# FFN Winograd products: weight sums formed by accumulating DMA with a sign-flipped scheme, early first products for four groups, reordered norms and output tail

A Trainium2 kernel in Tile, reviewed for correctness before it was run.

## The reference

~~~python
import jax, jax.numpy as jnp
from jax import lax
import numpy as np
D_MODEL = 2048
BATCH = 1
SEQ = 512
DEPTH = 1
N_HEADS_MLA = 8
Q_LORA_RANK = 512
KV_LORA_RANK = 512
QK_NOPE_DIM = 128
QK_ROPE_DIM = 64
QK_HEAD_DIM = QK_NOPE_DIM + QK_ROPE_DIM
V_HEAD_DIM = 128
MLA_WIDTH = N_HEADS_MLA * V_HEAD_DIM
N_HEADS_SB = 8
SB_HEAD_DIM = 128
SB_WIDTH = N_HEADS_SB * SB_HEAD_DIM
D_FF = -(-8 * D_MODEL // (3 * 256)) * 256
D_IN = Q_LORA_RANK + KV_LORA_RANK + QK_ROPE_DIM + 3 * SB_WIDTH + 2 * D_MODEL
Q_BLOCK = 128
ROPE_THETA = 10000.0
EPS = 1e-6
kernel_name = "hybrid_mla_stickbreaking_gated_block"
def _rms(x, g):
    xf = x.astype(jnp.float32)
    y = xf * lax.rsqrt(jnp.mean(xf * xf, axis=-1, keepdims=True) + EPS)
    return (y * g.astype(jnp.float32)).astype(x.dtype)
def _rope(x, pos):
    half = x.shape[-1] // 2
    freqs = ROPE_THETA ** (-jnp.arange(half, dtype=jnp.float32) / half)
    ang = pos.astype(jnp.float32)[..., None] * freqs
    cos = jnp.cos(ang)[:, :, None, :]
    sin = jnp.sin(ang)[:, :, None, :]
    xf = x.astype(jnp.float32)
    x1, x2 = xf[..., :half], xf[..., half:]
    return jnp.concatenate([x1 * cos - x2 * sin, x1 * sin + x2 * cos], axis=-1).astype(x.dtype)
def _mla_attention(q, k, v):
    S = q.shape[2]
    scale = QK_HEAD_DIM ** -0.5
    outs = []
    for i in range(S // Q_BLOCK):
        end = (i + 1) * Q_BLOCK
        qb = q[:, :, i * Q_BLOCK:end]
        s = jnp.einsum('bhqd,bhkd->bhqk', qb, k[:, :, :end]).astype(jnp.float32) * scale
        qi = i * Q_BLOCK + jnp.arange(Q_BLOCK)
        ki = jnp.arange(end)
        s = jnp.where(ki[None, :] <= qi[:, None], s, -jnp.inf)
        p = jax.nn.softmax(s, axis=-1).astype(v.dtype)
        outs.append(jnp.einsum('bhqk,bhkd->bhqd', p, v[:, :, :end]))
    return jnp.concatenate(outs, axis=2)
def _stick_breaking(q, k, v):
    S = q.shape[2]
    scale = SB_HEAD_DIM ** -0.5
    outs = []
    for i in range(S // Q_BLOCK):
        end = (i + 1) * Q_BLOCK
        qb = q[:, :, i * Q_BLOCK:end]
        z = jnp.einsum('bhqd,bhkd->bhqk', qb, k[:, :, :end]).astype(jnp.float32) * scale
        qi = i * Q_BLOCK + jnp.arange(Q_BLOCK)
        ki = jnp.arange(end)
        mask = ki[None, :] < qi[:, None]
        log_beta = jax.nn.log_sigmoid(z)
        log_one_minus = jnp.where(mask, jax.nn.log_sigmoid(-z), 0.0)
        tail = lax.cumsum(log_one_minus, axis=3, reverse=True) - log_one_minus
        a = jnp.where(mask, jnp.exp(log_beta + tail), 0.0).astype(v.dtype)
        outs.append(jnp.einsum('bhqk,bhkd->bhqd', a, v[:, :, :end]))
    return jnp.concatenate(outs, axis=2)
def _layer(x, c_act, pos, w_ada, b_ada, g_norm1, g_norm2, w_in, g_q_latent, g_kv_latent,
           w_uq, w_ukv, g_q_head, g_k_head, w_proj_mla, w_proj_sb, w_out, w_ffn_in, w_ffn_out):
    B, S, _ = x.shape
    ada = (c_act @ w_ada + b_ada)[:, None, :]
    sh1, sc1, gt1, sh2, sc2, gt2 = jnp.split(ada, 6, axis=-1)
    h = _rms(x, g_norm1) * (1 + sc1) + sh1
    proj = h @ w_in
    offs = np.cumsum([Q_LORA_RANK, KV_LORA_RANK, QK_ROPE_DIM, SB_WIDTH, SB_WIDTH, SB_WIDTH, D_MODEL])
    c_q, c_kv, k_pe, q_sb, k_sb, v_sb, gl_a, gl_b = jnp.split(proj, [int(o) for o in offs], axis=-1)
    q = (_rms(c_q, g_q_latent) @ w_uq).reshape(B, S, N_HEADS_MLA, QK_HEAD_DIM)
    kv = (_rms(c_kv, g_kv_latent) @ w_ukv).reshape(B, S, N_HEADS_MLA, QK_NOPE_DIM + V_HEAD_DIM)
    k_nope, v = kv[..., :QK_NOPE_DIM], kv[..., QK_NOPE_DIM:]
    k_pe_h = jnp.broadcast_to(k_pe[:, :, None, :], (B, S, N_HEADS_MLA, QK_ROPE_DIM))
    k = jnp.concatenate([k_nope, k_pe_h], axis=-1)
    q = _rms(q, g_q_head)
    k = _rms(k, g_k_head)
    q = jnp.concatenate([q[..., :QK_NOPE_DIM], _rope(q[..., QK_NOPE_DIM:], pos)], axis=-1)
    k = jnp.concatenate([k[..., :QK_NOPE_DIM], _rope(k[..., QK_NOPE_DIM:], pos)], axis=-1)
    y_a = _mla_attention(q.transpose(0, 2, 1, 3), k.transpose(0, 2, 1, 3), v.transpose(0, 2, 1, 3))
    y_a = y_a.transpose(0, 2, 1, 3).reshape(B, S, MLA_WIDTH)
    to_heads = lambda t: t.reshape(B, S, N_HEADS_SB, SB_HEAD_DIM).transpose(0, 2, 1, 3)
    y_b = _stick_breaking(to_heads(q_sb), to_heads(k_sb), to_heads(v_sb))
    y_b = y_b.transpose(0, 2, 1, 3).reshape(B, S, SB_WIDTH)
    merged = jax.nn.sigmoid(gl_a) * (y_a @ w_proj_mla) + jax.nn.sigmoid(gl_b) * (y_b @ w_proj_sb)
    x = x + gt1 * (merged @ w_out)
    h2 = _rms(x, g_norm2) * (1 + sc2) + sh2
    gate, up = jnp.split(h2 @ w_ffn_in, 2, axis=-1)
    x = x + gt2 * ((jax.nn.silu(gate) * up) @ w_ffn_out)
    return x
def setup_inputs(seed: int = 0) -> dict:
    key = jax.random.key(seed)
    ks = jax.random.split(key, 24)
    f32 = jnp.float32
    def nrm(k, shape, fan_in):
        return jax.random.normal(k, shape, f32) * (fan_in ** -0.5)
    def gain(k, n):
        return 1.0 + 0.02 * jax.random.normal(k, (DEPTH, n), f32)
    x = jax.random.normal(ks[0], (BATCH, SEQ, D_MODEL), f32)
    c = jax.random.normal(ks[1], (BATCH, D_MODEL), f32)
    offset = jax.random.randint(ks[2], (BATCH, 1), 0, 1024, dtype=jnp.int32)
    positions = offset + jnp.arange(SEQ, dtype=jnp.int32)[None, :]
    return {
        "x": x,
        "c": c,
        "positions": positions,
        "w_ada": nrm(ks[3], (DEPTH, D_MODEL, 6 * D_MODEL), D_MODEL),
        "b_ada": 0.02 * jax.random.normal(ks[4], (DEPTH, 6 * D_MODEL), f32),
        "g_norm1": gain(ks[5], D_MODEL),
        "g_norm2": gain(ks[6], D_MODEL),
        "w_in": nrm(ks[7], (DEPTH, D_MODEL, D_IN), D_MODEL),
        "g_q_latent": gain(ks[8], Q_LORA_RANK),
        "g_kv_latent": gain(ks[9], KV_LORA_RANK),
        "w_uq": nrm(ks[10], (DEPTH, Q_LORA_RANK, N_HEADS_MLA * QK_HEAD_DIM), Q_LORA_RANK),
        "w_ukv": nrm(ks[11], (DEPTH, KV_LORA_RANK, N_HEADS_MLA * (QK_NOPE_DIM + V_HEAD_DIM)), KV_LORA_RANK),
        "g_q_head": gain(ks[12], QK_HEAD_DIM),
        "g_k_head": gain(ks[13], QK_HEAD_DIM),
        "w_proj_mla": nrm(ks[14], (DEPTH, MLA_WIDTH, D_MODEL), MLA_WIDTH),
        "w_proj_sb": nrm(ks[15], (DEPTH, SB_WIDTH, D_MODEL), SB_WIDTH),
        "w_out": nrm(ks[16], (DEPTH, D_MODEL, D_MODEL), D_MODEL),
        "w_ffn_in": nrm(ks[17], (DEPTH, D_MODEL, 2 * D_FF), D_MODEL),
        "w_ffn_out": nrm(ks[18], (DEPTH, D_FF, D_MODEL), D_FF),
    }
def reference(x, c, positions, w_ada, b_ada, g_norm1, g_norm2, w_in, g_q_latent, g_kv_latent,
              w_uq, w_ukv, g_q_head, g_k_head, w_proj_mla, w_proj_sb, w_out, w_ffn_in, w_ffn_out):
    c_act = jax.nn.silu(c)
    for l in range(DEPTH):
        x = _layer(x, c_act, positions, w_ada[l], b_ada[l], g_norm1[l], g_norm2[l], w_in[l],
                   g_q_latent[l], g_kv_latent[l], w_uq[l], w_ukv[l], g_q_head[l], g_k_head[l],
                   w_proj_mla[l], w_proj_sb[l], w_out[l], w_ffn_in[l], w_ffn_out[l])
    return x
_drawn_inputs = setup_inputs
def setup_inputs(seed=0):
    import zlib
    import numpy as np
    out = dict(_drawn_inputs(seed))
    spreads = {}
    factors = {'g_norm1': 6.739,
     'g_norm2': 4.083,
     'g_q_latent': 8.0,
     'g_kv_latent': 8.0,
     'g_q_head': 8.0,
     'g_k_head': 8.0}
    for name, (base, spread) in spreads.items():
        noise = np.random.default_rng([zlib.crc32(name.encode()), seed]).standard_normal(out[name].shape)
        drawn = base * np.exp(spread * noise) if base else spread * noise
        out[name] = __import__('jax').numpy.asarray(drawn.astype(out[name].dtype))
    for name, factor in factors.items():
        out[name] = (out[name] * factor).astype(out[name].dtype)
    return out
~~~

## The kernel before

This version passed the check below.

Parts that the change does not touch are left out, as marked.

~~~python
import math
from contextlib import ExitStack
import numpy as np
import concourse.bass as bass
import concourse.tile as tile
from concourse import mybir
from concourse._compat import with_exitstack
F32 = mybir.dt.float32
F32R = mybir.dt.float32r
BF16 = mybir.dt.bfloat16
I32 = mybir.dt.int32
AF = mybir.ActivationFunctionType
ALU = mybir.AluOpType
P = 128
T = 512
NT = T // P
D = 2048
KD = D // P
LAT = 512
KL = LAT // P
H = 8
DFF = 5632
FT = DFF // P
FG = FT // 4
EPS = 1e-6
SC_MLA = 192 ** -0.5
SC_SB = 128 ** -0.5
NEG = -1.0e30
NE = 12
NF = 20
HSTEP = 2
GF = (1, 1)
C_B = 0
C_G1 = 96
C_G2 = 112
C_GQL = 128
C_GKVL = 132
C_GQN = 136
C_GKN = 137
C_GQR = 138
C_GKR = 139
NCOL = 140
TWO_PI = 2.0 * math.pi
# ... lines 44 to 46 left out
MAGIC = 1.5 * 2 ** 23
# ... lines 48 to 58 left out
class Ordered:
    def __init__(self, tc, engine):
        self.tc, self.engine, self.on = tc, engine, False
    def __getattr__(self, name):
        f = getattr(self.engine, name)
        def call(*a, **kw):
            ins = f(*a, **kw)
            return self.tc.keep_in_program_order(ins) if self.on else ins
        return call
@with_exitstack
def kernel_body(
# ... lines 70 to 87 left out
    w_ff2: bass.AP,
    outT: bass.AP,
):
    nc = tc.nc
    vec, act, pe = Ordered(tc, nc.vector), Ordered(tc, nc.scalar), Ordered(tc, nc.tensor)
    cp = ctx.enter_context(tc.tile_pool(name="cp", bufs=1))
    tp = ctx.enter_context(tc.tile_pool(name="tp", bufs=68))
    sp = ctx.enter_context(tc.tile_pool(name="sp", bufs=4))
    wp = ctx.enter_context(tc.tile_pool(name="wp", bufs=3))
    rp_cm = tc.tile_pool(name="rp", bufs=4)
    rp = rp_cm.__enter__()
    ep_cm = tc.tile_pool(name="ep", bufs=1)
    ep = ep_cm.__enter__()
    dp = ctx.enter_context(tc.tile_pool(name="dp", bufs=1, space=bass.MemoryType.DRAM))
    pp = ctx.enter_context(tc.tile_pool(name="pp", bufs=1, space=bass.MemoryType.PSUM))
    uid = [0]
    def nm(s):
        uid[0] += 1
        return f"{s}_{uid[0]}"
    def t2(name, dtype=F32, w=T):
        return tp.tile([P, w], dtype, tag="t2", name=nm(name))
    gpark = [dp.tile([P, T], F32, name=f"gpark_{g}") for g in range(NE + NF)]
    ypark = [dp.tile([P, T], F32, name=f"ypark_{g}") for g in range(H)]
    xpark = [dp.tile([P, T], F32, name=f"xpark_{g}") for g in range(KD)]
    onesw = ep.tile([P, T], F32, name="onesw")
    nc.gpsimd.memset(onesw, 1.0)
    PSB = {"mm": 3, "s": 2, "t": 2, "y": 1}
    def ps(tag, w=T):
        return pp.tile([P, w], F32, tag=tag, name=nm("ps_" + tag), bufs=PSB[tag])
    def small(name, w):
        return sp.tile([P, w], F32, tag="sm8" if w <= 8 else "sm", name=nm(name), bufs=24)
    cols = cp.tile([P, NCOL], F32, name="cols")
    nc.scalar.dma_start(cols, cols_d)
    consts = cp.tile([P, 2 * P + 2], F32, name="consts")
# ... lines 122 to 126 left out
    ones = cp.tile([P, P], F32, name="ones")
    vec.memset(ones, 1.0)
    onesr = cp.tile([P, P], F32R, name="onesr")
    vec.tensor_copy(onesr, ones)
    swapr = cp.tile([P, P], F32R, name="swapr")
    vec.tensor_copy(swapr, swap)
    eps_c = cp.tile([P, 1], F32, name="eps_c")
    vec.memset(eps_c, EPS)
    hpi_c = cp.tile([P, 1], F32, name="hpi_c")
    vec.memset(hpi_c, math.pi / 2)
    identb = cp.tile([P, P], BF16, name="identb")
    vec.tensor_copy(identb, ident)
    zerob = cp.tile([P, P], BF16, name="zerob")
    vec.memset(zerob, 0.0)
    maskb = cp.tile([P, P], BF16, name="maskb")
    nc.gpsimd.affine_select(maskb, zerob, pattern=[[-1, P]], compare_op=ALU.is_ge, fill=NEG,
                            base=0, channel_multiplier=1)
    def col(i, n=1):
        return cols[:, i:i + n]
    def sync_dma(dst, src):
        tc.keep_in_program_order(nc.sync.dma_start(dst, src))
    def load(src, w=2048):
        raw = rp.tile([P, w], F32, tag="raw", name=nm("raw"))
        sync_dma(raw, src)
        return raw
    def split_w(raw, a, b):
        hi = wp.tile([P, b - a], F32R, tag="whi", name=nm("whi"), bufs=3)
        lo = wp.tile([P, b - a], F32R, tag="wlo", name=nm("wlo"), bufs=3)
        act.copy(hi, raw[:, a:b])
        vec.tensor_tensor(lo, raw[:, a:b], hi.bitcast(F32), ALU.subtract)
        return hi, lo
    def split_t(src, name):
        hi = t2(name + "h", F32R)
        lo = t2(name + "l", F32R)
        act.copy(hi, src)
        vec.tensor_tensor(lo, src, hi.bitcast(F32), ALU.subtract)
        return hi, lo
    def mm3(out, a, b, start, stop, **kw):
        (ah, al), (bh, bl) = a, b
        pe.matmul(out, ah, bl, start=start, stop=False, **kw)
        pe.matmul(out, ah, bh, start=False, stop=False, **kw)
        pe.matmul(out, al, bh, start=False, stop=stop, **kw)
    def sl(pair, a, b):
        return pair[0][:, a:b], pair[1][:, a:b]
# ... lines 171 to 175 left out
    def fetch(s):
        fn, src, w, a, b = s
        if chunk_now[0] is not src:
            chunk_now[0], chunk_now[1] = src, load(src, w)
        return split_w(chunk_now[1], a, b)
    ahead = {}
    todo = []
    def pull():
        if todo:
            k = todo.pop(0)
            ahead[k] = fetch(steps[k])
    def run_steps():
        todo.extend(i for i, s in enumerate(steps) if s[1] is not None)
        for i, s in enumerate(steps):
            if s[1] is None:
                s[0]()
                continue
            if i not in ahead:
                pull()
            if s[0] not in pulls_itself and not ahead.keys() - {i}:
                pull()
            s[0](ahead.pop(i))
    cb = ep.tile([P, D], F32, name="cb")
    cps = []
    ctags = ("mm", "mm", "mm", "s")
    for i in range(D // T):
        cr = t2("crow")[0:1, :]
        nc.scalar.dma_start(cr, c_d[:, i * T:(i + 1) * T])
        act.activation(cr, cr, AF.Silu)
        o = ps(ctags[i])
        pe.matmul(o, ones[0:1, :], cr, start=True, stop=True)
        cps.append(o)
    ada = {k: cp.tile([P, KD], F32, name="ada_" + k) for k in ("gs1", "sh1", "gt1", "gs2", "sh2", "gt2")}
    ADA = {"sh1": 0, "gs1": 1, "gt1": 2, "sh2": 3, "gs2": 4, "gt2": 5}
    def ada_tile(name, j, src):
        ada_part(name, j, src)
        if name[:2] == "gs":
            dst = ada[name][:, j:j + 1]
            g = col((C_G1 if name == "gs1" else C_G2) + j)
            vec.scalar_tensor_tensor(dst, dst, 1.0, g, ALU.add, ALU.mult)
    def ada_part(name, j, src):
        raw = load(src)
        dst = ada[name][:, j:j + 1]
        tc.keep_in_program_order(nc.vector.tensor_tensor_reduce(
            raw, raw, cb, 1.0, col(C_B + 16 * ADA[name] + j), ALU.mult, ALU.add, dst))
    ada_left = [(n, j) for n in ("gt1", "gs2", "sh2", "gt2") for j in range(KD)]
    def ada_step():
        if ada_left:
            n, j = ada_left.pop(0)
            ada_tile(n, j, w_ada[ADA[n] * KD + j])
    xt = []
    for k in range(KD):
        t = t2("xt")
        sync_dma(t, xT[k * P:(k + 1) * P, :])
        xt.append(t)
    def rsqrt_cols(ms, n, w):
# ... lines 232 to 240 left out
    def diag_cols(r, c0):
        out = []
        rh, rl = small("rh", 4), small("rl", 4)
        vec.tensor_copy(rh.bitcast(F32R), r[:, c0:c0 + 4])
        vec.tensor_tensor(rl, r[:, c0:c0 + 4], rh, ALU.subtract)
        for part in (rh, rl):
            dg = t2("diag", F32R)
# ... lines 248 to 251 left out
    def row_of(o, dg):
        pe.matmul(o, onesr, dg[0], start=True, stop=False)
        pe.matmul(o, onesr, dg[1], start=False, stop=True)
    def colsum(o, sq, first=True, last=True):
        for t in range(NT):
            pe.matmul(o[:, t:t + 1], sq[:, t * P:(t + 1) * P], ones[:, 0:1],
# ... lines 258 to 343 left out
    h = []
    def make_h(k, early=False):
        if k:
            ada_tile("gs1", k, w_ada[1 * KD + k])
# ... lines 348 to 362 left out
    LTAG = ("t", "t", "s", "s", "mm", "mm", "mm", "y")
# ... lines 364 to 489 left out
    gqk = cp.tile([P, 1], F32, name="gqk")
# ... lines 491 to 660 left out
    for hh in range(H):
# ... lines 662 to 670 left out
        else:
            sw = 1024 if last else 1536
        src = mla_chunk(sw)
        hd.v = vpair
# ... lines 675 to 678 left out
        step(qk, src, sw, 0, 1024)
        if prev is not None:
            step(lambda prev=prev: (att_av(prev, 0), att_av(prev, 1)))
        step(lambda hd=hd: mla_norm(hd))
        gate_fill(1)
        if hd.j == 0:
# ... lines 685 to 687 left out
            step(v_part, src, sw, 1024, 2048)
        elif not last:
            step(mla_rope_q, src, sw, 1024, 1536)
        else:
            gate_fill(1)
        step(lambda hd=hd: (mla_s(hd, 0), mla_s(hd, 1)))
# ... lines 694 to 699 left out
        if hd.j == 0:
            step(lambda hd=hd: hd.v.__setitem__(1, mla_v(st["wv"], 1)))
        else:
            gate_fill(1)
            if not last:
                step(mla_rope_fin)
        step(lambda hd=hd: att_t(hd, 0))
        gate_fill(1)
        step(lambda hd=hd: att_t(hd, 1))
    if st.get("fhalf", 0):
        gate_fill(1)
    bgtail = heads[-1]
    step(lambda: bgq.append(lambda hd=bgtail: (att_av(hd, 0), att_av(hd, 1))))
    def sb_s(hd, i):
        n = (i + 1) * P
        nn = max(n, 256)
        s = ps("s")
        qs = slice(i * P, (i + 1) * P)
        mm3(s[:, 0:nn], (hd.q[0][:, qs], hd.q[1][:, qs]), sl(hd.k, 0, nn), True, True)
        a, u = t2("sa"), t2("su")
        act.activation(a[:, 0:n], s[:, 0:n], AF.Sigmoid, scale=SC_SB)
        act.activation(u[:, 0:n], s[:, 0:n], AF.Sigmoid, scale=-SC_SB)
        dg = slice(i * P, n)
        nc.gpsimd.affine_select(a[:, dg], a[:, dg], pattern=[[-1, P]], compare_op=ALU.is_gt, fill=0.0,
                                base=0, channel_multiplier=1)
        nc.gpsimd.affine_select(u[:, dg], u[:, dg], pattern=[[-1, P]], compare_op=ALU.is_gt, fill=1.0,
                                base=0, channel_multiplier=1)
        vec.tensor_tensor_scan(u[:, 0:n][:, ::-1], u[:, 0:n][:, ::-1], onesw[:, 0:n], 1.0,
                                     ALU.mult, ALU.min)
        vec.tensor_tensor(a[:, 0:n - 1], a[:, 0:n - 1], u[:, 1:n], ALU.mult)
        hd.p[i] = a
# ... lines 731 to 745 left out
    def sb_qk(hd, nme, half, w):
        if half == 0:
            st["sbp"] = ps("mm")
        dense(st["sbp"], h, 8, 8 * half, KD, w)
        if half == 1:
            setattr(hd, nme, split_t(st.pop("sbp"), "sb" + nme))
        sgap()
    def sb_v(hd, c, w):
        if c == 0:
            st["vb"] = [ps("mm"), ps("mm")]
        for t in range(NT):
            for kk in range(4):
                k = 4 * c + kk
                mm3(st["vb"][t // 2][:, (t % 2) * 256:(t % 2 + 1) * 256], sl(h[k], t * P, (t + 1) * P),
                    sl(w, kk * 256, (kk + 1) * 256),
                    k == 0 and t % 2 == 0, k == KD - 1, skip_group_check=True)
        sgap()
        if c == 3:
            hd.v.extend(evac_v(st.pop("vb")))
    w_sb_f = [w_sb[i] for i in range(24)]
    for hp in range(H // 2):
        vt = []
        for j in range(2):
            hd = Head()
            hd.key = ("b", 2 * hp + j)
            hd.j = j
            hd.p = [None] * 4
# ... lines 773 to 783 left out
            step(lambda hd=hd: bgq.extend(sb_head_stages(hd)))
    while filler:
        gate_fill(1)
        step(sgap)
    mg = [None] * KD
    sgt = {}
    w_pf = [[w_pa[i] for i in range(8)], [w_pb[i] for i in range(8)]]
    def gate_get(g):
        if g in parked and g not in sgt:
            s = t2("sg")
            sync_dma(s, parked[g])
            sgt[g] = s
    y_mla = []
    def y_back(i):
        if i < H:
            y = t2("yl")
            sync_dma(y, ypark[i])
            y_mla.append(y)
        if i >= 2:
            y_mla[i - 2] = split_t(y_mla[i - 2], "ya")
    def merge(b, m, w):
        if b == 1 and m == 0:
            while bgq:
                gap()
        for g in range(16 * b + m, min(16 * b + m + 3, 16 * b + 16)):
            gate_get(g)
        p = ps("mm")
        dense(p, y_sb if b else y_mla, 8, 0, 8, w)
        sg = sgt.pop(16 * b + m)
        vec.tensor_tensor(sg, sg, p, ALU.mult)
        if b == 1:
            mg[m] = sg
            if 2 <= m < H + 4:
                y_back(m - 2)
        else:
            vec.tensor_tensor(sg, sg, mg[m], ALU.add)
            mg[m] = split_t(sg, "mg")
        sgap()
    step(lambda: setattr(vec, 'on', True))
    for b in (1, 0):
        for m2 in range(8):
            for mi in range(2):
                step(lambda w, b=b, m=2 * m2 + mi: merge(b, m, w), w_pf[b][m2], 2048, mi * 1024, (mi + 1) * 1024)
    def merge_done():
        while ada_left:
            ada_step()
    step(merge_done)
    step(lambda: setattr(vec, 'on', False))
    x1 = []
    LM = KD - 1
    def out_half(m, half, w):
        if half == 0:
            st["xr"] = t2("xr")
            sync_dma(st["xr"], xT[m * P:(m + 1) * P, :])
            st["op"] = ps("mm")
        dense(st["op"], mg, 8, 8 * half, KD, w)
        if half == 1:
            xr = st.pop("xr")
            vec.scalar_tensor_tensor(xr, st.pop("op"), ada["gt1"][:, m:m + 1], xr, ALU.mult, ALU.add)
            x1.append(xr)
            nc.gpsimd.dma_start(xpark[m], xr)
            sq = t2("sq")
            act.activation(sq, xr, AF.Square)
            if m == LM - 1:
                tc.keep_in_program_order(nc.scalar.activation(small("warm", 1), eps_c, AF.Sqrt))
            if m == 0:
                st["ssq"] = sq
            else:
                vec.tensor_tensor(st["ssq"], st["ssq"], sq, ALU.add)
    w_out_f = [w_out[m] for m in range(KD)]
    for m in range(KD - 1):
        for half in range(2):
            step(lambda w, m=m, half=half: out_half(m, half, w), w_out_f[m], 2048, half * 1024, (half + 1) * 1024)
    def half_cols(th):
        return slice(th * 256, th * 256 + 256)
    def last_mm(th, ks):
        c = half_cols(th)
        for k in ks:
            w = st["lw"][k // 8]
            mm3(st["lp"][th][:, 0:256], sl(w, (k % 8) * P, (k % 8 + 1) * P), (mg[k][0][:, c], mg[k][1][:, c]),
                k == 0, k == KD - 1)
    def last_evac(th):
        c = half_cols(th)
        xr = x1[LM]
        vec.scalar_tensor_tensor(xr[:, c], st["lp"][th][:, 0:256], ada["gt1"][:, LM:LM + 1], xr[:, c],
                                 ALU.mult, ALU.add)
        nc.gpsimd.dma_start(xpark[LM][:, c], xr[:, c])
        sq = t2("sq")
        act.activation(sq[:, 0:256], xr[:, c], AF.Square)
        vec.tensor_tensor(sq[:, 0:256], sq[:, 0:256], st["ssq"][:, c], ALU.add)
        st["sqh"] = sq
    def last_sum(th):
        o = ps("y")
        for t in range(2):
            pe.matmul(o[:, t:t + 1], st["sqh"][:, t * P:(t + 1) * P], ones[:, 0:1],
                             start=True, stop=True)
        ms = small("ms", 2)
        vec.tensor_copy(ms, o[:, 0:2])
        r = rsqrt_cols(ms, D, 2)
        st["dgh"] = t2("diag")
        for t in range(2):
            vec.tensor_scalar(st["dgh"][:, t * P:(t + 1) * P], ident, r[:, t:t + 1], None, ALU.mult)
    def last_row(th):
        o = ps("y")
        pe.matmul(o[:, 0:256], ones, st.pop("dgh")[:, 0:256], start=True, stop=True)
        act.copy(st["rstd2"][:, half_cols(th)], o[:, 0:256])
    X = {}
    def norm2(k, th):
        c = half_cols(th)
        gs, sh = ada["gs2"][:, k:k + 1], ada["sh2"][:, k:k + 1]
        t = x1[k][:, c]
        vec.scalar_tensor_tensor(t, t, gs, st["rstd2"][:, c], ALU.mult, ALU.mult)
        name = ((1, 1), (1, 2), (2, 1), (2, 2))[2 * th + k // 8]
        if name != (2, 1):
            x = t2("x", F32R)
            act.activation(x[:, 0:256], t, AF.Identity, bias=sh)
            vec.scalar_tensor_tensor(x[:, 256:512], t, sh, x[:, 0:256].bitcast(F32), ALU.add, ALU.subtract)
            X[name, k % 8] = x[:, 0:256], x[:, 256:512]
        act.activation(t, t, AF.Identity, bias=sh)
    def sums(a, b, put):
        lo, hi = slice(0, 256), slice(256, 512)
        s12, s34 = t2("s12"), t2("s34")
        vec.tensor_tensor(s12[:, lo], a[:, hi], b[:, hi], ALU.add)
        vec.tensor_tensor(s12[:, hi], s12[:, lo], a[:, lo], ALU.subtract)
        put(1, split_t(s12, "x12"))
        vec.tensor_tensor(s34[:, lo], a[:, lo], a[:, hi], ALU.subtract)
        vec.tensor_tensor(s34[:, hi], b[:, lo], s12[:, hi], ALU.subtract)
        put(3, split_t(s34, "x34"))
    def x_sums(j):
        def put(i, pair):
            h_, l_ = pair
            X[i, j] = h_[:, 0:256], l_[:, 0:256]
            X[i + 1, j] = h_[:, 256:512], l_[:, 256:512]
        sums(x1[j], x1[j + 8], put)
        x1[j] = x1[j + 8] = None
    def last_a(w):
        xr = t2("xr")
        sync_dma(xr, xT[LM * P:(LM + 1) * P, :])
        x1.append(xr)
        st["lw"] = [w]
        st["lp"] = [ps("mm"), ps("mm")]
        st["rstd2"] = t2("rstd")
        last_mm(0, range(0, 8))
    def last_b(w):
# ... lines 928 to 930 left out
        st["rp2"] = ctx.enter_context(tc.tile_pool(name="rp2", bufs=10, reuse_waits="tile"))
        ffn_begin()
        vec.on = act.on = pe.on = True
        last_mm(0, range(8, 16))
        last_evac(0)
        last_mm(1, range(0, 5))
        last_sum(0)
        last_mm(1, range(5, 10))
        last_row(0)
        last_mm(1, range(10, 16))
        last_evac(1)
        vec.on = act.on = False
        st["lw"] = None
    step(last_a, w_out_f[LM], 2048, 0, 1024)
    step(last_b, w_out_f[LM], 2048, 1024, 2048)
    raws = {}
    BLOCK = {"11": (0, 0), "21": (1, 0), "12": (0, 1), "22": (1, 1)}
    def raw_src(key):
        stage, g, blk, j = key
        kh, col_ = BLOCK[blk]
        if stage == "b":
            q, g = g
            return (w_ff2[g * 4 + 2 * q + col_].rearrange("p (m h x) -> p m h x", m=4, h=2)[:, :, kh], False)
        kp = kh * 4 + j
        if g == 0:
            return w_ff0[kp].rearrange("p (x u c) -> p x u c", u=2, c=P)[:, :, col_], True
        src = w_ff1[(g - 1) * 8 + col_:g * 8:2, :, kp * 256:(kp + 1) * 256]
        return src.rearrange("m p x -> p m x"), False
    def raw_load(key):
        if key in raws:
            return
        r = st["rp2"].tile([P, 1024], F32, tag="raw2", name=nm("raw2"))
        src, km = raw_src(key)
        sync_dma(r.rearrange("p (a b) -> p a b", b=128 if km else 256), src)
        raws[key] = r
    def kmc(key, ap):
        if key[0] == "a" and key[1] == 0:
            return ap.rearrange("p (k m c) -> p k m c", k=2, m=4)
        return ap.rearrange("p (m k c) -> p k m c", k=2, m=4)
    PROD = {
        "P1": ((1, 1), "11", None), "P5": (1, "12", "11"), "P7": (3, "22", "12"), "P3": (4, "22", None),
        "P6": (2, "22", "11"), "P2": ((1, 2), "21", None), "P4": ((2, 2), "21", "22"),
    }
    INTO = {"P5": "11", "P7": "12", "P6": "22", "P4": "21"}
    LAST = {"P7": ("12",), "P6": ("11",), "P4": ("21", "22")}
    def piece_keys(stage, g, prod, j):
        _, x, y = PROD[prod]
        return [(stage, g, b, j) for b in (y, x) if b]
    def piece_make(stage, g, prod, j):
        _, x, y = PROD[prod]
        key = (stage, g, x, j)
        if y:
            kd = (stage, g, INTO[prod], j)
            vec.tensor_tensor(raws[kd], raws[key], raws[stage, g, y, j], ALU.subtract)
            key = kd
        r = raws[key]
        hi = wp.tile([P, 1024], F32R, tag="whi", name=nm("whi"), bufs=3)
        lo = wp.tile([P, 1024], F32R, tag="wlo", name=nm("wlo"), bufs=3)
        v4 = lambda t: t.rearrange("p (k m c) -> p k m c", k=2, m=4)
        act.copy(v4(hi), kmc(key, r))
        vec.tensor_tensor(v4(lo), kmc(key, r), v4(hi).bitcast(F32), ALU.subtract)
        for b in LAST.get(prod, ()):
            del raws[stage, g, b, j]
        return hi, lo
    ev = []
    made = {}
    cur = {"load": 0, "make": 0}
    pieces = []
    def add_piece(args, use):
        pieces.append(args)
        ev.append((len(pieces) - 1, use))
    def add_do(fn):
        ev.append((None, fn))
    def ahead_to(i, n_make, n_load):
        while cur["load"] < min(i + n_load + 1, len(pieces)) or cur["make"] < min(i + n_make + 1, len(pieces)):
            if cur["load"] <= cur["make"] or cur["load"] < min(i + n_load + 1, len(pieces)):
                for key in piece_keys(*pieces[cur["load"]]):
                    raw_load(key)
                cur["load"] += 1
            else:
                made[cur["make"]] = piece_make(*pieces[cur["make"]])
                cur["make"] += 1
    def run_ev():
        for i, fn in ev:
            if i is None:
                fn()
            else:
                ahead_to(i, 2, 6)
                fn(made.pop(i))
    def ffn_begin():
        ahead_to(0, 0, 3)
    def prod_mm(bank, hl, w, kk, first, last):
        wh, wl = w
        cs = slice(kk * 512, kk * 512 + 512)
        xh, xl = hl
        for t in range(2):
            mm3(bank[t], (xh[:, t * P:(t + 1) * P], xl[:, t * P:(t + 1) * P]), (wh[:, cs], wl[:, cs]),
                first, last, skip_group_check=True)
    def tb(*tags):
        return [ps(t) for t in tags]
    def ffn_in_group(g, order):
        G = {}
        n = KD // 4
        def product(prod, bank, start, stop):
            def use(w, j):
                if j == 0 and start:
                    G[bank] = tb(*{"A": ("s", "s"), "B": ("t", "t"), "C": ("mm", "mm"), "D": ("mm", "y")}[bank])
                for kk in range(2):
                    prod_mm(G[bank], X[PROD[prod][0], 2 * j + kk], w, kk, start and j == 0 and kk == 0,
                            stop and j == n - 1 and kk == 1)
            for j in range(n):
                add_piece(("a", g, prod, j), lambda w, j=j: use(w, j))
        def both(fn):
            add_do(lambda: [fn(t) for t in range(2)])
        def copy_to(name, bank):
            def fn(t):
                G[name, t] = t2(name)
                act.copy(G[name, t], G[bank][t])
            both(fn)
        def add_bank(name, bank, out=None):
            def fn(t):
                dst = G[name, t] if out is None else t2(out)
                vec.tensor_tensor(dst, G[name, t], G[bank][t], ALU.add)
                G[out or name, t] = dst
            both(fn)
        def after_p6(t):
            u, z = G["u", t], G["z", t]
            vec.tensor_tensor(z, z, u, ALU.add)
            c12 = t2("c12")
            vec.tensor_tensor(c12, u, G["B"][t], ALU.add)
            G["c12", t] = c12
        def after_p2(t):
            s = t2("silu")
            act.activation(s, G["A"][t], AF.Silu)
            vec.tensor_tensor(s, s, G["c12", t], ALU.mult)
            G["a1", t] = s
            G["c12", t] = None
        def after_p4(t):
            u = G["u", t]
            vec.tensor_tensor(u, u, G["C"][t], ALU.add)
            act.activation(u, u, AF.Silu)
            vec.tensor_tensor(u, u, G["z", t], ALU.mult)
            G["a2", t] = u
            G["z", t] = None
        product("P1", "A", True, False)
        copy_to("p1", "A")
        if g > 0:
            add_do(lambda: act_back2(g - 1))
        product("P5", "B", True, False)
        copy_to("z", "B")
        product("P7", "C", True, False)
        add_bank("z", "C")
        product("P3", "B", False, True)
        product("P6", "D", True, True)
        def u_of(t):
            vec.tensor_tensor(G["p1", t], G["p1", t], G["D"][t], ALU.add)
            G["u", t] = G.pop(("p1", t))
        both(u_of)
        both(after_p6)
        product("P2", "A", False, True)
        both(after_p2)
        product("P4", "C", False, True)
        both(after_p4)
        add_do(lambda: act_back1(g))
        groups[g] = G
    groups = {}
    apark = [dp.tile([P, 7 * T], F32, name=f"apark_{i}") for i in range(2 * FG)]
    yraw = {}
    def pk(i, a, n, part):
        return apark[i].rearrange("p (a h x) -> p a h x", h=2, x=256)[:, a:a + n, part]
    def park(i, a, pair):
        for part, t in enumerate(pair):
            nc.gpsimd.dma_start(pk(i, a, 2, part), t.bitcast(F32).rearrange("p (a x) -> p a x", a=2))
    def back(src, j, o):
        for b in range(2):
            for t in range(2):
                c = j + 2 * b
                pe.transpose(o[:, b * 256 + t * P:b * 256 + (t + 1) * P], src[t][:, c * P:(c + 1) * P], ident)
    def act_back1(g):
        src = [groups[g].pop(("a1", t)) for t in range(2)]
        for j in range(2):
            o = ps(("mm", "y")[j])
            back(src, j, o)
            y = t2("y1")
            act.copy(y, o)
            park(2 * g + j, 0, split_t(y, "y1"))
            yraw[g, j] = y
    def act_back2(g):
        src = [groups[g].pop(("a2", t)) for t in range(2)]
        for j in range(2):
            o = ps(("mm", "y")[j])
            back(src, j, o)
            y2 = t2("y2")
            act.copy(y2, o)
            y1 = yraw.pop((g, j))
            x = t2("x22", F32R)
            act.copy(x[:, 0:256], y2[:, 256:512])
            vec.tensor_tensor(x[:, 256:512], y2[:, 256:512], x[:, 0:256].bitcast(F32), ALU.subtract)
            nc.gpsimd.dma_start(apark[2 * g + j].rearrange("p (a x) -> p a x", x=T)[:, 2], x.bitcast(F32))
            lo, hi = slice(0, 256), slice(256, 512)
            s12, s34 = t2("s12"), t2("s34")
            vec.tensor_tensor(s12[:, lo], y2[:, lo], y2[:, hi], ALU.add)
            vec.tensor_tensor(s12[:, hi], s12[:, lo], y1[:, lo], ALU.subtract)
            park(2 * g + j, 3, split_t(s12, "y12"))
            vec.tensor_tensor(s34[:, lo], y1[:, lo], y2[:, lo], ALU.subtract)
            vec.tensor_tensor(s34[:, hi], y1[:, hi], s12[:, hi], ALU.subtract)
            park(2 * g + j, 5, split_t(s34, "y34"))
    def first_norms():
        for k in range(8):
            norm2(k, 0)
    add_do(first_norms)
    ffn_in_group(0, None)
    def at_product(n, fn):
        i = next(i for i, e in enumerate(ev) if e[0] == n)
        ev.insert(i, (None, fn))
    at_product(1, lambda: last_sum(1))
    at_product(2, lambda: last_row(1))
    def second_norms():
        for k in range(8):
            norm2(k + 8, 0)
            norm2(k, 1)
            norm2(k + 8, 1)
            x_sums(k)
    at_product(3, second_norms)
    for g in range(1, FG):
        ffn_in_group(g, None)
    CH = ((0, 1, 2), (3, 4), (5, 6), (7, 8), (9, 10))
    NAMES = {"P1": (1, 1), "P5": 1, "P7": 3, "P3": 4, "P6": 2, "P2": (1, 2), "P4": (2, 2)}
    SLOT = {(1, 1): 0, (1, 2): 1, (2, 2): 2, 1: 3, 2: 4, 3: 5, 4: 6}
    ORDER = ("P1", "P5", "P7", "P3", "P6", "P2", "P4")
    BANK = {"P1": "A", "P2": "A", "P5": "B", "P3": "B", "P7": "C", "P4": "C", "P6": "D"}
    TAGS = {"A": ("s", "s"), "B": ("t", "t"), "C": ("mm", "mm"), "D": ("mm", "y")}
    Y = {}
    acc = {}
    fin = {}
    def y_load(ci, prod):
        c = SLOT[NAMES[prod]]
        for g in CH[ci]:
            for j in range(2):
                t = t2("yb", F32R)
                sync_dma(t.bitcast(F32), apark[2 * g + j][:, c * T:(c + 1) * T])
                Y[g, j, prod] = t
    def ffn_out_chunk(ci, q):
        B = {}
        gs = CH[ci]
        final = ci == len(CH) - 1
        def evac(prod):
            for t in range(2):
                bank = B[BANK[prod]][t]
                if ci == 0:
                    a = t2("acc")
                    act.copy(a, bank)
                    acc[q, prod, t] = a
                else:
                    a = acc[q, prod, t]
                    vec.tensor_tensor(a, a, bank, ALU.add)
                if final:
                    finish(q, prod, t)
        for prod in ORDER:
            start = prod in ("P1", "P5", "P7", "P6")
            if ci == 0 and q == 0:
                add_do(lambda prod=prod: y_load(0, prod))
            for gi, g in enumerate(gs):
                def use(w, prod=prod, gi=gi, g=g, start=start):
                    b = BANK[prod]
                    if gi == 0 and start:
                        B[b] = tb(*TAGS[b])
                    for kk in range(2):
                        y = Y[g, kk, prod]
                        prod_mm(B[b], (y[:, 0:256], y[:, 256:512]), w, kk, start and gi == 0 and kk == 0,
                                gi == len(gs) - 1 and kk == 1)
                        if q == 1:
                            del Y[g, kk, prod]
                add_piece(("b", (q, g), prod, 0), use)
            add_do(lambda prod=prod: evac(prod))
            if prod == "P1" and ci == q == 0:
                add_do(lambda: act_back2(FG - 1))
            if q == 1 and ci + 1 < len(CH):
                add_do(lambda prod=prod: y_load(ci + 1, prod))
    def finish(q, prod, t):
        get = lambda n: acc[q, n, t]
        if prod == "P6":
            u = get("P6")
            vec.tensor_tensor(u, u, get("P1"), ALU.add)
            z = get("P5")
            vec.tensor_tensor(z, z, get("P7"), ALU.add)
            vec.tensor_tensor(z, z, u, ALU.add)
            c12 = get("P3")
            vec.tensor_tensor(c12, c12, u, ALU.add)
            fin[q, 2, 2, t], fin[q, 1, 2, t] = z, c12
        if prod == "P2":
            fin[q, 1, 1, t] = get("P2")
        if prod == "P4":
            c = get("P4")
            vec.tensor_tensor(c, c, get("P6"), ALU.add)
            fin[q, 2, 1, t] = c
    def out_tiles(q, col_):
        xr_ = {}
        for i in range(4):
            m = 4 * (2 * q + col_) + i
            xr = t2("xo")
            sync_dma(xr, xpark[m])
            xr_[i] = xr
        for i in range(4):
            m = 4 * (2 * q + col_) + i
            o = ps(("mm", "y")[i % 2])
            for r in range(2):
                for t in range(2):
                    pe.transpose(o[:, (2 * r + t) * P:(2 * r + t + 1) * P],
                                 fin[q, r + 1, col_ + 1, t][:, i * P:(i + 1) * P], ident)
            xr = xr_[i]
            vec.scalar_tensor_tensor(xr, o, ada["gt2"][:, m:m + 1], xr, ALU.mult, ALU.add)
            (nc.gpsimd if m < 14 else nc.sync).dma_start(outT[m * P:(m + 1) * P, :], xr)
    for ci in range(len(CH)):
        for q in range(2):
            ffn_out_chunk(ci, q)
            if ci == len(CH) - 1:
                for col_ in (1, 0):
                    add_do(lambda q=q, col_=col_: out_tiles(q, col_))
    run_steps()
    run_ev()
def _km(w):
    k, m = w.shape
    return w.reshape(k // P, P, m // P, P)
def _mmajor(w):
    t = _km(w)
    return np.ascontiguousarray(t.transpose(2, 1, 0, 3)).reshape(w.shape[1] // P, P, -1)
def _pack(inputs):
# ... lines 1259 to 1270 left out
    f["c"] = np.ascontiguousarray(a["c"].reshape(1, D))
    f["w_ada"] = np.ascontiguousarray(a["w_ada"][0].T).reshape(6 * KD, P, D)
    wi = a["w_in"][0]
    lat = _km(wi[:, :8 * P]).reshape(8, 2, P, 8, P)
# ... lines 1275 to 1303 left out
    fi = _km(a["w_ffn_in"][0])
    idx = np.arange(FT).reshape(FG, 4)
    order = np.stack([idx, idx + FT], axis=2).reshape(FG, 8)
    f0 = fi[:, :, order[0]].reshape(8, 2, P, 8, P)
    f["w_ff0"] = np.ascontiguousarray(f0.transpose(0, 2, 1, 3, 4)).reshape(8, P, 2048)
    f1 = fi[:, :, order[1:].reshape(-1)]
    f["w_ff1"] = np.ascontiguousarray(f1.transpose(2, 1, 0, 3)).reshape(80, P, 2048)
    fo = _km(a["w_ffn_out"][0]).reshape(FG, 4, P, 4, 4, P)
    f["w_ff2"] = np.ascontiguousarray(fo.transpose(0, 3, 2, 4, 1, 5)).reshape(FG * 4, P, 2048)
    return f
_INS = ["xT", "pos", "cols", "consts", "c", "w_ada", "w_lat", "w_kpe", "w_mla", "w_sb",
        "w_gate", "w_pa", "w_pb", "w_out", "w_ff0", "w_ff1", "w_ff2"]
def kernel(**inputs):
    import concourse.bacc as _bacc
    from concourse.bass_utils import run_bass_kernel_spmd as _run
    packed = _pack(inputs)
    nc = _bacc.Bacc("TRN2", target_bir_lowering=False, num_devices=1)
    arrays, args = {}, []
    for name in _INS:
        a = np.ascontiguousarray(packed[name])
        arrays[f"in_{name}_dram"] = a
        args.append(nc.dram_tensor(f"in_{name}_dram", a.shape, mybir.dt.from_np(a.dtype),
                                   kind="ExternalInput").ap())
    args.append(nc.dram_tensor("out_0_dram", (D, T), F32, kind="ExternalOutput").ap())
# ... lines 1328 to 1332 left out
~~~

## The change

The feed-forward part multiplies 2x2 block matrices with seven products per group. The change flips signs so that every weight combination becomes a pure sum. That lets an accumulating DMA on the GpSimd queue build the sums in the raw tile, in place of a VectorE subtraction. Groups 0 to 3 run their two plain products first, parking the results of groups 1 to 3 in DRAM, so that the second-half norms and X sums can spread over many matmuls. The output tiles of the last chunk are loaded early and finished after P2 and P4, once the quadrants they read are complete.

~~~diff
--- before.py
+++ after.py
@@ -29,8 +29,9 @@
 NE = 12
 NF = 20
 HSTEP = 2
 GF = (1, 1)
+NPRE = 4
 C_B = 0
 C_G1 = 96
 C_G2 = 112
 C_GQL = 128
@@ -887,8 +888,12 @@
         o = ps("y")
         pe.matmul(o[:, 0:256], ones, st.pop("dgh")[:, 0:256], start=True, stop=True)
         act.copy(st["rstd2"][:, half_cols(th)], o[:, 0:256])
     X = {}
+    ngt2 = cp.tile([P, KD], F32, name="ngt2")
+    def minus_gt2():
+        vec.tensor_scalar(ngt2, ada["gt2"], -1.0, None, ALU.mult)
+    step(minus_gt2)
     def norm2(k, th):
         c = half_cols(th)
         gs, sh = ada["gs2"][:, k:k + 1], ada["sh2"][:, k:k + 1]
         t = x1[k][:, c]
@@ -902,13 +907,13 @@
         act.activation(t, t, AF.Identity, bias=sh)
     def sums(a, b, put):
         lo, hi = slice(0, 256), slice(256, 512)
         s12, s34 = t2("s12"), t2("s34")
-        vec.tensor_tensor(s12[:, lo], a[:, hi], b[:, hi], ALU.add)
-        vec.tensor_tensor(s12[:, hi], s12[:, lo], a[:, lo], ALU.subtract)
+        vec.tensor_tensor(s12[:, lo], b[:, hi], a[:, hi], ALU.subtract)
+        vec.scalar_tensor_tensor(s12[:, hi], s12[:, lo], -1.0, a[:, lo], ALU.mult, ALU.subtract)
         put(1, split_t(s12, "x12"))
         vec.tensor_tensor(s34[:, lo], a[:, lo], a[:, hi], ALU.subtract)
-        vec.tensor_tensor(s34[:, hi], b[:, lo], s12[:, hi], ALU.subtract)
+        vec.scalar_tensor_tensor(s34[:, hi], b[:, lo], -1.0, s12[:, hi], ALU.mult, ALU.subtract)
         put(3, split_t(s34, "x34"))
     def x_sums(j):
         def put(i, pair):
             h_, l_ = pair
@@ -942,9 +947,8 @@
         vec.on = act.on = False
         st["lw"] = None
     step(last_a, w_out_f[LM], 2048, 0, 1024)
     step(last_b, w_out_f[LM], 2048, 1024, 2048)
-    raws = {}
     BLOCK = {"11": (0, 0), "21": (1, 0), "12": (0, 1), "22": (1, 1)}
     def raw_src(key):
         stage, g, blk, j = key
         kh, col_ = BLOCK[blk]
@@ -955,61 +959,76 @@
         if g == 0:
             return w_ff0[kp].rearrange("p (x u c) -> p x u c", u=2, c=P)[:, :, col_], True
         src = w_ff1[(g - 1) * 8 + col_:g * 8:2, :, kp * 256:(kp + 1) * 256]
         return src.rearrange("m p x -> p m x"), False
-    def raw_load(key):
-        if key in raws:
-            return
-        r = st["rp2"].tile([P, 1024], F32, tag="raw2", name=nm("raw2"))
+    def raw_tile(key, r=None):
         src, km = raw_src(key)
-        sync_dma(r.rearrange("p (a b) -> p a b", b=128 if km else 256), src)
-        raws[key] = r
+        new = r is None
+        if new:
+            r = st["rp2"].tile([P, 1024], F32, tag="raw2", name=nm("raw2"))
+        dst = r.rearrange("p (a b) -> p a b", b=128 if km else 256)
+        if new:
+            sync_dma(dst, src)
+        else:
+            nc.gpsimd.dma_start(dst, src, accum_op=ALU.add)
+        return r
     def kmc(key, ap):
         if key[0] == "a" and key[1] == 0:
             return ap.rearrange("p (k m c) -> p k m c", k=2, m=4)
         return ap.rearrange("p (m k c) -> p k m c", k=2, m=4)
     PROD = {
-        "P1": ((1, 1), "11", None), "P5": (1, "12", "11"), "P7": (3, "22", "12"), "P3": (4, "22", None),
-        "P6": (2, "22", "11"), "P2": ((1, 2), "21", None), "P4": ((2, 2), "21", "22"),
+        "P1": ((1, 1), "a", "11", True), "P5": (1, "a", "+12", True), "P7": (3, "b", "12+22", False),
+        "P3": (4, "b", "22", False), "P6": (2, "a", "+22", True), "P2": ((1, 2), "b", "21", False),
+        "P4": ((2, 2), "a", "+21", False),
+        "E1": ((1, 1), "a", "11", False), "E2": ((1, 2), "b", "21", False),
+        "F5": (1, "a", "11+12", True),
     }
-    INTO = {"P5": "11", "P7": "12", "P6": "22", "P4": "21"}
-    LAST = {"P7": ("12",), "P6": ("11",), "P4": ("21", "22")}
-    def piece_keys(stage, g, prod, j):
-        _, x, y = PROD[prod]
-        return [(stage, g, b, j) for b in (y, x) if b]
-    def piece_make(stage, g, prod, j):
-        _, x, y = PROD[prod]
-        key = (stage, g, x, j)
-        if y:
-            kd = (stage, g, INTO[prod], j)
-            vec.tensor_tensor(raws[kd], raws[key], raws[stage, g, y, j], ALU.subtract)
-            key = kd
-        r = raws[key]
+    raws = {}
+    def piece_load(i):
+        stage, g, prod, j = pieces[i]
+        _, tl, blk, keep = PROD[prod]
+        if blk[0] != "+":
+            raws[i] = raw_tile((stage, g, blk[:2], j))
+    def piece_add(i):
+        stage, g, prod, j = pieces[i]
+        raw_tile((stage, g, PROD[prod][2][-2:], j), raws[i])
+    def piece_make(i):
+        stage, g, prod, j = pieces[i]
+        _, tl, blk, keep = PROD[prod]
+        key = (stage, g, blk[-2:], j)
+        r = raws.pop(i)
         hi = wp.tile([P, 1024], F32R, tag="whi", name=nm("whi"), bufs=3)
         lo = wp.tile([P, 1024], F32R, tag="wlo", name=nm("wlo"), bufs=3)
         v4 = lambda t: t.rearrange("p (k m c) -> p k m c", k=2, m=4)
         act.copy(v4(hi), kmc(key, r))
         vec.tensor_tensor(v4(lo), kmc(key, r), v4(hi).bitcast(F32), ALU.subtract)
-        for b in LAST.get(prod, ()):
-            del raws[stage, g, b, j]
+        if keep:
+            n = next(n for n in range(i + 1, len(pieces))
+                     if pieces[n][:2] == (stage, g) and pieces[n][3] == j and PROD[pieces[n][2]][2][0] == "+")
+            raws[n] = r
+            piece_add(n)
         return hi, lo
     ev = []
     made = {}
-    cur = {"load": 0, "make": 0}
+    cur = {"load": 0, "add": 0, "make": 0}
     pieces = []
     def add_piece(args, use):
         pieces.append(args)
         ev.append((len(pieces) - 1, use))
     def add_do(fn):
         ev.append((None, fn))
     def ahead_to(i, n_make, n_load):
-        while cur["load"] < min(i + n_load + 1, len(pieces)) or cur["make"] < min(i + n_make + 1, len(pieces)):
-            if cur["load"] <= cur["make"] or cur["load"] < min(i + n_load + 1, len(pieces)):
-                for key in piece_keys(*pieces[cur["load"]]):
-                    raw_load(key)
+        end = len(pieces)
+        while cur["load"] < min(i + n_load + 1, end) or cur["make"] < min(i + n_make + 1, end):
+            if cur["load"] < min(i + n_load + 1, end):
+                piece_load(cur["load"])
                 cur["load"] += 1
             else:
-                made[cur["make"]] = piece_make(*pieces[cur["make"]])
+                while cur["add"] < min(cur["make"] + 4, cur["load"]):
+                    if "+" in PROD[pieces[cur["add"]][2]][2][1:]:
+                        piece_add(cur["add"])
+                    cur["add"] += 1
+                made[cur["make"]] = piece_make(cur["make"])
                 cur["make"] += 1
     def run_ev():
         for i, fn in ev:
             if i is None:
@@ -1027,11 +1046,35 @@
             mm3(bank[t], (xh[:, t * P:(t + 1) * P], xl[:, t * P:(t + 1) * P]), (wh[:, cs], wl[:, cs]),
                 first, last, skip_group_check=True)
     def tb(*tags):
         return [ps(t) for t in tags]
-    def ffn_in_group(g, order):
-        G = {}
+    def ffn_in_early(g, i):
+        G = groups.setdefault(g, {})
+        prod = ("E1", "E2")[i]
+        for j in range(KD // 4):
+            def use(w, j=j):
+                if i == j == 0:
+                    G["A"] = tb(*(("s", "s"), ("t", "t"))[g % 2])
+                for kk in range(2):
+                    prod_mm(G["A"], X[PROD[prod][0], 2 * j + kk], w, kk, i == 0 and j == 0 and kk == 0,
+                            i == 1 and j == KD // 4 - 1 and kk == 1)
+            add_piece(("a", g, prod, j), use)
+        def out():
+            for t in range(2):
+                x = t2(("p1", "s1")[i])
+                act.activation(x, G["A"][t], (AF.Copy, AF.Silu)[i])
+                if g > 0:
+                    nc.gpsimd.dma_start(epark[g, i, t], x)
+                else:
+                    G[("p1", "s1")[i], t] = x
+        add_do(out)
+    def ffn_in_group(g, early):
+        G = groups.setdefault(g, {})
         n = KD // 4
+        def fetch_early(name):
+            for t in range(2):
+                G[name, t] = t2(name)
+                sync_dma(G[name, t], epark[g, ("p1", "s1").index(name), t])
         def product(prod, bank, start, stop):
             def use(w, j):
                 if j == 0 and start:
                     G[bank] = tb(*{"A": ("s", "s"), "B": ("t", "t"), "C": ("mm", "mm"), "D": ("mm", "y")}[bank])
@@ -1059,10 +1102,13 @@
             c12 = t2("c12")
             vec.tensor_tensor(c12, u, G["B"][t], ALU.add)
             G["c12", t] = c12
         def after_p2(t):
-            s = t2("silu")
-            act.activation(s, G["A"][t], AF.Silu)
+            if early:
+                s = G.pop(("s1", t))
+            else:
+                s = t2("silu")
+                act.activation(s, G["A"][t], AF.Silu)
             vec.tensor_tensor(s, s, G["c12", t], ALU.mult)
             G["a1", t] = s
             G["c12", t] = None
         def after_p4(t):
@@ -1071,14 +1117,19 @@
             act.activation(u, u, AF.Silu)
             vec.tensor_tensor(u, u, G["z", t], ALU.mult)
             G["a2", t] = u
             G["z", t] = None
-        product("P1", "A", True, False)
-        copy_to("p1", "A")
-        if g > 0:
+        if early and g > 0:
+            add_do(lambda: fetch_early("p1"))
+        elif not early:
+            product("P1", "A", True, False)
+            copy_to("p1", "A")
+        if g > 0 and not early:
             add_do(lambda: act_back2(g - 1))
-        product("P5", "B", True, False)
+        product("F5" if early else "P5", "B", True, False)
         copy_to("z", "B")
+        if g > 0 and early:
+            add_do(lambda: act_back2(g - 1))
         product("P7", "C", True, False)
         add_bank("z", "C")
         product("P3", "B", False, True)
         product("P6", "D", True, True)
@@ -1086,15 +1137,19 @@
             vec.tensor_tensor(G["p1", t], G["p1", t], G["D"][t], ALU.add)
             G["u", t] = G.pop(("p1", t))
         both(u_of)
         both(after_p6)
-        product("P2", "A", False, True)
+        if not early:
+            product("P2", "A", False, True)
+        elif g > 0:
+            add_do(lambda: fetch_early("s1"))
         both(after_p2)
         product("P4", "C", False, True)
         both(after_p4)
         add_do(lambda: act_back1(g))
-        groups[g] = G
     groups = {}
+    epark = {(g, i, t): dp.tile([P, T], F32, name=f"epark_{g}_{i}_{t}")
+             for g in range(1, NPRE) for i in range(2) for t in range(2)}
     apark = [dp.tile([P, 7 * T], F32, name=f"apark_{i}") for i in range(2 * FG)]
     yraw = {}
     def pk(i, a, n, part):
         return apark[i].rearrange("p (a h x) -> p a h x", h=2, x=256)[:, a:a + n, part]
@@ -1128,33 +1183,36 @@
             vec.tensor_tensor(x[:, 256:512], y2[:, 256:512], x[:, 0:256].bitcast(F32), ALU.subtract)
             nc.gpsimd.dma_start(apark[2 * g + j].rearrange("p (a x) -> p a x", x=T)[:, 2], x.bitcast(F32))
             lo, hi = slice(0, 256), slice(256, 512)
             s12, s34 = t2("s12"), t2("s34")
-            vec.tensor_tensor(s12[:, lo], y2[:, lo], y2[:, hi], ALU.add)
-            vec.tensor_tensor(s12[:, hi], s12[:, lo], y1[:, lo], ALU.subtract)
+            vec.tensor_tensor(s12[:, lo], y2[:, hi], y2[:, lo], ALU.subtract)
+            vec.scalar_tensor_tensor(s12[:, hi], s12[:, lo], -1.0, y1[:, lo], ALU.mult, ALU.subtract)
             park(2 * g + j, 3, split_t(s12, "y12"))
             vec.tensor_tensor(s34[:, lo], y1[:, lo], y2[:, lo], ALU.subtract)
-            vec.tensor_tensor(s34[:, hi], y1[:, hi], s12[:, hi], ALU.subtract)
+            vec.scalar_tensor_tensor(s34[:, hi], y1[:, hi], -1.0, s12[:, hi], ALU.mult, ALU.subtract)
             park(2 * g + j, 5, split_t(s34, "y34"))
     def first_norms():
         for k in range(8):
             norm2(k, 0)
     add_do(first_norms)
-    ffn_in_group(0, None)
+    for g in range(0, NPRE, 2):
+        for i in range(2):
+            ffn_in_early(g, i)
+            ffn_in_early(g + 1, i)
+    for g in range(FG):
+        ffn_in_group(g, g < NPRE)
     def at_product(n, fn):
         i = next(i for i, e in enumerate(ev) if e[0] == n)
         ev.insert(i, (None, fn))
+    def second_norms(k):
+        norm2(k, 1)
+        norm2(k + 8, 1)
+        x_sums(k)
     at_product(1, lambda: last_sum(1))
     at_product(2, lambda: last_row(1))
-    def second_norms():
-        for k in range(8):
-            norm2(k + 8, 0)
-            norm2(k, 1)
-            norm2(k + 8, 1)
-            x_sums(k)
-    at_product(3, second_norms)
-    for g in range(1, FG):
-        ffn_in_group(g, None)
+    for k in range(8):
+        at_product(3 + k // 2, lambda k=k: norm2(k + 8, 0))
+        at_product(7 + 3 * k, lambda k=k: second_norms(k))
     CH = ((0, 1, 2), (3, 4), (5, 6), (7, 8), (9, 10))
     NAMES = {"P1": (1, 1), "P5": 1, "P7": 3, "P3": 4, "P6": 2, "P2": (1, 2), "P4": (2, 2)}
     SLOT = {(1, 1): 0, (1, 2): 1, (2, 2): 2, 1: 3, 2: 4, 3: 5, 4: 6}
     ORDER = ("P1", "P5", "P7", "P3", "P6", "P2", "P4")
@@ -1202,8 +1260,17 @@
                         if q == 1:
                             del Y[g, kk, prod]
                 add_piece(("b", (q, g), prod, 0), use)
             add_do(lambda prod=prod: evac(prod))
+            if final and prod == "P5":
+                add_do(lambda: out_load(q, 1))
+            if final and prod == "P6":
+                add_do(lambda: out_load(q, 0))
+            if final and prod == "P2":
+                add_do(lambda: out_tiles(q, 1, (0, 1)))
+                add_do(lambda: out_tiles(q, 0, (0,)))
+            if final and prod == "P4":
+                add_do(lambda: out_tiles(q, 0, (1,)))
             if prod == "P1" and ci == q == 0:
                 add_do(lambda: act_back2(FG - 1))
             if q == 1 and ci + 1 < len(CH):
                 add_do(lambda prod=prod: y_load(ci + 1, prod))
@@ -1217,37 +1284,35 @@
             vec.tensor_tensor(z, z, u, ALU.add)
             c12 = get("P3")
             vec.tensor_tensor(c12, c12, u, ALU.add)
             fin[q, 2, 2, t], fin[q, 1, 2, t] = z, c12
+            c = get("P4")
+            vec.tensor_tensor(c, c, u, ALU.add)
         if prod == "P2":
             fin[q, 1, 1, t] = get("P2")
         if prod == "P4":
-            c = get("P4")
-            vec.tensor_tensor(c, c, get("P6"), ALU.add)
-            fin[q, 2, 1, t] = c
-    def out_tiles(q, col_):
-        xr_ = {}
+            fin[q, 2, 1, t] = get("P4")
+    xres = {}
+    def out_load(q, col_):
         for i in range(4):
             m = 4 * (2 * q + col_) + i
-            xr = t2("xo")
-            sync_dma(xr, xpark[m])
-            xr_[i] = xr
+            xres[m] = t2("xo")
+            sync_dma(xres[m], xpark[m])
+    def out_tiles(q, col_, rows):
         for i in range(4):
             m = 4 * (2 * q + col_) + i
             o = ps(("mm", "y")[i % 2])
-            for r in range(2):
+            for r in rows:
                 for t in range(2):
                     pe.transpose(o[:, (2 * r + t) * P:(2 * r + t + 1) * P],
                                  fin[q, r + 1, col_ + 1, t][:, i * P:(i + 1) * P], ident)
-            xr = xr_[i]
-            vec.scalar_tensor_tensor(xr, o, ada["gt2"][:, m:m + 1], xr, ALU.mult, ALU.add)
-            (nc.gpsimd if m < 14 else nc.sync).dma_start(outT[m * P:(m + 1) * P, :], xr)
+            xr = xres[m]
+            cs = slice(256 * rows[0], 256 * rows[-1] + 256)
+            vec.scalar_tensor_tensor(xr[:, cs], o[:, cs], (ngt2 if col_ == 0 else ada["gt2"])[:, m:m + 1], xr[:, cs], ALU.mult, ALU.add)
+            (nc.gpsimd if q == 0 or rows[-1] == 0 else nc.sync).dma_start(outT[m * P:(m + 1) * P, cs], xr[:, cs])
     for ci in range(len(CH)):
         for q in range(2):
             ffn_out_chunk(ci, q)
-            if ci == len(CH) - 1:
-                for col_ in (1, 0):
-                    add_do(lambda q=q, col_=col_: out_tiles(q, col_))
     run_steps()
     run_ev()
 def _km(w):
     k, m = w.shape
~~~

## The check

The check is the build for the chip, then a run in the instruction-level simulator with its race detector on. The run must end, and the outputs must be finite and agree with the reference within bounds. The ways it can end:

A. it passes
B. a data race: two accesses to the same memory (SBUF, PSUM or DRAM) that nothing orders, a PSUM bank conflict among them
C. a semaphore race: a wait that different increments can meet, or an increment or clear that is not ordered with a wait and can change what the wait sees
D. deadlock or hang: instructions wait on each other for ever, whether the build finds the cycle, the simulator stops, or the run times out
E. NaN or inf turns up in an output or on the way
F. wrong values: finite, but they differ from the reference by more than the check allows
G. a read of memory that was never written or still holds another tile's data, or an access out of bounds
H. the build refuses the kernel: no space, an operand or instruction that the hardware rules do not allow, or a check of the builder such as low-precision accumulation
I. the chip stops the program with an error

## The review, before the run

**Algebra.** Write A=[a b; c d] and W=[e f; g h]. `sums` now gives X1=d-c, X2=c-d-a, X3=a-c and X4=a+d-b-c. The weights are T5=e+f, T7=f+h, T6=e+f+h and T4=e+f+g+h.
- P1+P6+P7+P4 expands to ce+dg, which is C21 with the right sign. This matters because it goes through Silu.
- P1+P6+P5+P3 gives -(af+bh), and P1+P6+P7+P5 gives -(cf+dh). So column 2 (up) is negated.
- Both `a1` and `a2` are therefore -act. In stage b, column 0 comes out negated and column 1 positive. This matches `(ngt2 if col_ == 0 else ada["gt2"])`.
- `act_back2` uses the same four forms as `sums`.
- `minus_gt2` is a step after `merge_done`, so all of gt2 is written by then.

**Weight pieces.** The "a" tile goes 11, +12, +22, +21 through P1, P5, P6, P4, or from F5 in early groups.
- The `next(...)` search matches stage, g (or (q,g)) and j, and always finds the following "+" piece.
- For P7 and F5 the add is emitted before the make. `cur["add"]` runs to min(make+4, load), and load (i+7) exceeds make (i+2).
- All blocks of one g share one layout, so `kmc` and the accumulate destination agree.
- The accumulate is issued from `nc.gpsimd`. The Trainium skill's page "DMA: Bandwidth & Descriptors" says only that path may accumulate, and that such a DMA needs a semaphore wait against other accesses of the same bytes. The sync load, the ACT and VectorE reads and the next add all touch one tile, so Tile orders them as WAW, RAW and WAR.

**rp2, 10 slots.** Past the start-up loads, when piece L is loaded, everything through L-5 has been made. The worst case is P3 j=3: four "a" tiles plus P7 j3 and P3 j0..3, which is 9. Stage b with three groups needs 8. `whi`/`wlo` still hold i, i+1 and i+2, which is 3.

**t2, 68 slots.** This place deserves the least trust.
- The X tiles take 8+8+8+32 = 56.
- At `second_norms(7)`: 51 X, 2 x1, rstd, p1 2 and s1 2 make 58. Then X22, s12, s34 and four split tiles reach at most 65.
- Group 0 peaks at 56 + p1 2 + s1 2 + z 2 + c12 2 = 64.
- Groups 1 to 3 now run `act_back2(g - 1)` with z also live. The base is a2 2, yraw 2, p1 2 and z 2 = 8; adding y2, s12, s12h and s12l gives 12. That is exactly 68, once the x22 DMA has released its slot. That DMA depends on nothing later, so code order can always proceed.
- s1 is fetched only after P6.
- Last chunk, q=0: Y 28 + acc 28 + xo 8 = 64.

**PSUM.**
- Early groups alternate (s,s) and (t,t), and each pair is evacuated before g+2 takes it.
- Only the first E1 matmul has start, so E2 accumulates onto P1. The skill's PSUM page allows a synchronised read in mid-group, and the old P1 copy did the same.
- `act_back2` after the z copy needs mm and y while only B (t,t) is held.
- `out_tiles` between P2 and P4 finds C on two of the three mm banks and D released, so one mm and y are free. Each call reads only the columns it transposed (`cs`).

**Order of use.** X(1,2) is complete before piece 7 and E2 starts at piece 8. X sums are complete at piece 28 and F5 starts at 32. `last_row(1)` runs before any `norm2(k, 1)`. `fin` (1,2) and (2,2) are set at P6, (1,1) at P2 and (2,1) at P4, each before its `out_tiles`. Adding u into acc P4 before its last evacuation is only a reordering of the sum. `epark` keys cover g 1..3; group 0 stays in SBUF.

**Space and coverage.** `ngt2` adds 64 bytes per partition to a nearly full SBUF, a small risk. Every column of outT is written once.

**Numerics.** Operand magnitudes are like the old ones, and the sums stay fp32.

Chances: A 85, B 2, C 1, D 4, E 1, F 2, G 1, H 3, I 1.
Forecast: A.

## The result

The version passed the check. It also gave the right result on a Trainium2 chip.

## Why

The version passed the check and gave the right result on a chip. The explanation below comes from the code. No run with a part left out is shown.

**Signs.** With activations a, b, c, d and weights e, f, g, h as the four blocks:
- `sums` forms d-c, c-d-a, a-c and a+d-b-c.
- The weight tiles hold e, e+f, e+f+h and e+f+g+h in turn, with f+h, h and g in separate tiles.
- P1+P6 is ce+cf+ch-de-df-dh-af-ah. Adding P5 and P7 leaves -(cf+dh), adding P5 and P3 leaves -(af+bh), and adding P7 and P4 leaves ce+dg.
- So the gate column keeps its sign before `AF.Silu`, and the up column and both activation products come out negated.
- The second pass negates column 1 again, so only column 0 is left negative. `(ngt2 if col_ == 0 else ada["gt2"])` corrects exactly that.
- With the two swapped, the FFN term would enter with the wrong sign everywhere, finite but wrong (not run).

**The accumulating DMA.** One raw tile is loaded on the sync queue, read by `act.copy` and the VectorE subtract, and then added to by `nc.gpsimd.dma_start(dst, src, accum_op=ALU.add)`.
- In `piece_make` both reads are traced before `raws[n] = r` and `piece_add(n)`. The framework therefore sees write, read, write on one tile and makes the add wait.
- Calling `piece_add(n)` before the two reads would put the next block into the current piece (not run).
- For P7 and F5 the inner loop runs `cur["add"]` to `min(cur["make"] + 4, cur["load"])`, which is past the piece about to be made. If the bound stopped at `cur["make"]`, the piece would be split without its second block, and the late `piece_add` would find `raws[i]` already popped (not run).

**Raw slots.** Past the start-up loads, when piece L is loaded, L-4 to L are unmade. The worst window is the last P7 piece and four P3 pieces, five tiles, plus four kept tiles. That is 9 of 10.

**Order of X.** The eight `ffn_in_early` calls add four pieces each, 0 to 31.
- X(1,2) is finished by insertions at pieces 3 to 6, and its first user is piece 8, the first E2 of group 0.
- The last `second_norms` is inserted before piece 28, and the first user of the sums is F5 at piece 32.
- `last_row(1)` at piece 2 comes before the first `norm2(k, 1)` at piece 7.

**t2 slots.** X holds 56 of 68.
- In groups 1 to 3, `act_back2(g - 1)` now runs with z live. Two a2, two yraw, two p1 and two z make 64. With y2, s12 and its two split tiles the count is 68, once the `x22` tile has been stored.
- The old order called `act_back2` before z existed.
- Placing `fetch_early("s1")` before this point would add two tiles and raise this count, which is taken in code order, to 70 (not run).

**PSUM.** E1 and E2 of one group share a bank pair with a single start. Neighbouring groups use (s, s) and (t, t). `out_tiles` between P2 and P4 needs one mm and the y bank. C holds two of the three mm banks, and D has been evacuated.

**Output tail.** `finish` adds u into the P4 accumulator at P6, and P4's last bank is added later, so only the order of the additions changes. Column 0 is finished in two halves. Each `out_tiles` call reads only the `cs` columns that it transposed.

**Not settled.** The runs show that the slots sufficed, not how many were free. The t2 count assumes that a tile such as `st["rstd2"]` gives up its slot after its last access. Neither the size of the numerical error nor any gain in speed is shown.

## On a chip

A simulator pass alone would leave open whether the accumulating DMAs, which the Trainium skill's page "DMA: Bandwidth & Descriptors" describes as reading their destination and writing it later with nothing holding the bytes between, are really kept apart from the other accesses in silicon timing. Here the version also gave the right result on a Trainium2 chip, which shows no sign of a lost add in what was run there; nothing shown speaks for other timings.

## The review in hindsight

The forecast was right. The deciding steps were the full expansion of the seven products and the slot counts. The expansion showed that "column 0 comes out negated and column 1 positive", which ties the flipped `sums` to `ngt2`. The statement that the sync load, the reads and the next add "all touch one tile" closed the race over the new accumulating DMA.

The count of "exactly 68" is the thinnest step. It includes rstd at `second_norms(7)` but leaves it out for groups 1 to 3. That is right only if a tile's slot is freed after its last access and not when the Python reference goes away, since no printed line removes `st["rstd2"]`. The review did not state that assumption. The pass is consistent with it but does not measure it.

## What to carry to other kernels

When a product scheme has its signs flipped so that sums replace differences, expand every output block symbolically and carry the sign through each nonlinearity and each later pass to the final scale. When an accumulating DMA replaces an engine operation on a shared tile, check that every reader of the old value is traced before the add and every reader of the new value after it, and that the framework or a semaphore wait enforces that order, because the accumulate itself holds no bytes. When work is moved later, recount live tiles at its new place, since a value that is now alive beside it may use up the pool.
